# A change to a kernel

A Trainium2 kernel in Tile. Each change is traced through the code before it is run; then its result is given, and at the end why.

## The inputs

From the reference program:

~~~python
D_MODEL = 1024
BATCH = 1
SEQ = 1024
DEPTH = 1
N_META = 16
BLOCK = 128
WINDOW = 128
HEAD_DIM = 64
A_HEADS = D_MODEL // 256
A_V_DIM = 2 * HEAD_DIM
A_WIDTH = A_HEADS * A_V_DIM
B_HEADS = D_MODEL // 128
B_KV_HEADS = max(1, B_HEADS // 4)
B_GROUP = B_HEADS // B_KV_HEADS
B_WIDTH = B_HEADS * HEAD_DIM
D_FF = -(-8 * D_MODEL // (3 * 256)) * 256
EPS = 1e-6
QA_W = A_HEADS * 2 * HEAD_DIM
KA_W = A_HEADS * 2 * HEAD_DIM
VA_W = A_WIDTH
QB_W = B_WIDTH
KB_W = B_KV_HEADS * HEAD_DIM
VB_W = B_KV_HEADS * HEAD_DIM
GATE_W = D_MODEL
PROJ_W = QA_W + KA_W + VA_W + QB_W + KB_W + VB_W + 2 * GATE_W
kernel_name = "hybrid_diffattn_swa_gated_encoder"
_drawn_inputs = setup_inputs
def setup_inputs(seed: int = 0) -> dict:
    key = jax.random.key(seed)
    ks = jax.random.split(key, 20)
    def w(k, shape, fan_in):
        return jax.random.normal(k, shape, jnp.float32) * (fan_in ** -0.5)
    def gain(k, shape):
        return 1.0 + 0.02 * jax.random.normal(k, shape, jnp.float32)
    return {
        "x": jax.random.normal(ks[0], (BATCH, SEQ, D_MODEL), jnp.float32),
        "meta_tokens": jax.random.normal(ks[1], (N_META, D_MODEL), jnp.float32),
        "norm_mix": gain(ks[2], (DEPTH, D_MODEL)),
        "w_in": w(ks[3], (DEPTH, D_MODEL, PROJ_W), D_MODEL),
        "lambda_q1": 0.1 * jax.random.normal(ks[4], (DEPTH, HEAD_DIM), jnp.float32),
        "lambda_k1": 0.1 * jax.random.normal(ks[5], (DEPTH, HEAD_DIM), jnp.float32),
        "lambda_q2": 0.1 * jax.random.normal(ks[6], (DEPTH, HEAD_DIM), jnp.float32),
        "lambda_k2": 0.1 * jax.random.normal(ks[7], (DEPTH, HEAD_DIM), jnp.float32),
        "subln_gain": gain(ks[8], (DEPTH, A_V_DIM)),
        "sink_logits": 0.5 * jax.random.normal(ks[9], (DEPTH, B_HEADS), jnp.float32),
        "w_branch_a": w(ks[10], (DEPTH, A_WIDTH, D_MODEL), A_WIDTH),
        "w_branch_b": w(ks[11], (DEPTH, B_WIDTH, D_MODEL), B_WIDTH),
        "w_out": w(ks[12], (DEPTH, D_MODEL, D_MODEL), D_MODEL),
        "norm_ffn": gain(ks[13], (DEPTH, D_MODEL)),
        "w_ff_gate": w(ks[14], (DEPTH, D_MODEL, D_FF), D_MODEL),
        "w_ff_up": w(ks[15], (DEPTH, D_MODEL, D_FF), D_MODEL),
        "w_ff_down": w(ks[16], (DEPTH, D_FF, D_MODEL), D_FF),
        "norm_final": gain(ks[17], (D_MODEL,)),
    }
def setup_inputs(seed=0):
    import zlib
    import numpy as np
    out = dict(_drawn_inputs(seed))
    spreads = {}
    factors = {'norm_mix': 3.231,
     'lambda_k1': 3.904,
     'lambda_q2': 4.143,
     'subln_gain': 6.242,
     'sink_logits': 64.0,
     'norm_ffn': 3.974,
     'norm_final': 8.264}
    for name, (base, spread) in spreads.items():
        noise = np.random.default_rng([zlib.crc32(name.encode()), seed]).standard_normal(out[name].shape)
        drawn = base * np.exp(spread * noise) if base else spread * noise
        out[name] = __import__('jax').numpy.asarray(drawn.astype(out[name].dtype))
    for name, factor in factors.items():
        out[name] = (out[name] * factor).astype(out[name].dtype)
    return out
~~~

## The kernel

This version passes the check below. Parts that the changes do not touch are left out, as marked.

~~~python
from contextlib import ExitStack
from itertools import chain
import concourse.bass as bass
import concourse.tile as tile
from concourse import mybir
from concourse.masks import make_identity
from concourse._compat import with_exitstack
F32 = mybir.dt.float32
F32R = mybir.dt.float32r
BF16 = mybir.dt.bfloat16
I32 = mybir.dt.int32
AF = mybir.ActivationFunctionType
# ... lines 13 to 16 left out
P = 128
S = 1024
D = 1024
NM = 16
L = S + NM
DC = D // P
NT = S // P
# ... lines 24 to 29 left out
EPS = 1e-6
LAMBDA_INIT = 0.2
FAR = 1e32
SC = 5
N_WAIT = 3
PP2 = 2
COMBINE_POOL = (0, 1, 2, 3)
SLOTS = "sgsgsngsgsgstntnt"
SLOTS_LAST = "sgsgsngsgsstntnt"
S_BUFS = (2, 2)
AT_BUFS = 2
# ... lines 41 to 47 stand in the diff
W_BUFS = 2
X_BUFS = 2
T_LAG = 1
V_AT = 2
E_STEPS = 1
# ... lines 53 to 61 stand in the diff
C_QA, C_KA, C_VA, C_QB, C_KB, C_VB, C_GA, C_GB = 0, 512, 1024, 1536, 2048, 2176, 2304, 3328
@with_exitstack
def encoder_block(ctx: ExitStack, tc: tile.TileContext, x, meta, norm_mix, w_in, lq1, lk1, lq2, lk2,
                  subln, sink, w_ba, w_bb, w_o, norm_ffn, w_g, w_u, w_d, norm_final, out, dbg=None):
    nc = tc.nc
    x = x[0]
    out = out[0]
    w_in, w_ba, w_bb, w_o = w_in[0], w_ba[0], w_bb[0], w_o[0]
    w_g, w_u, w_d = w_g[0], w_u[0], w_d[0]
    def f32(ap):
        return ap.bitcast(F32)
    def pool(name, side="left", space=None, bufs=1):
        kw = {} if space is None else {"space": space}
        if space is not DRAM:
            kw["reuse_waits"] = "tile"
        cm = tc.tile_pool(name=name, bufs=bufs, side=side, **kw)
        p = cm.__enter__()
        return p, lambda: cm.__exit__(None, None, None)
# ... lines 80 to 82 left out
    def bank(p, tag, name, bufs):
        return p.tile([P, 512], F32, tag=tag, name=name, bufs=bufs)
    qa_d = [dram.tile([2, P, S], F32, name=f"qa_d{h}") for h in range(AH)]
    ka_d = [dram.tile([2, P, L], F32, name=f"ka_d{h}") for h in range(AH)]
    va_d = [dram.tile([P, 2, 9, P], F32, name=f"va_d{h}") for h in range(AH)]
    g_d = [dram.tile([P, S], F32, name=f"g_d{i}") for i in range(16)]
    ya_d = [dram.tile([P, S], F32, name=f"ya_d{h}") for h in range(4)]
    yb_d = [dram.tile([P, S], F32, name=f"yb_d{h}") for h in range(4)]
# ... lines 91 to 96 left out
    def split(hi, lo, src, lo_eng):
        nc.scalar.activation(hi, src, AF.Copy)
        lo_eng.tensor_tensor(lo, src, f32(hi), ALU.subtract)
    def rstd_of(ss, n, parts, name):
        r = small.tile([P, 1], F32, tag="rstd", name=name)
        nc.gpsimd.tensor_scalar(r[:parts], ss, 1.0 / n, EPS, ALU.mult, ALU.add)
        nc.gpsimd.tensor_tensor(r[:parts], r[:parts], neg_half[:parts, 0:1], ALU.pow)
        return r
    def row(p, src, n, name):
        t = p.tile([P, n], F32, name=name, bufs=1)
        nc.sync.dma_start(t, src.broadcast_to([P, n]))
        return t
    def normed(p, src, parts, gain, name, tag="xn", bufs=2, on_pool=False):
        xn = p.tile([P, D], F32, tag=tag, name=f"xn_{name}", bufs=bufs)
        ss = small.tile([P, 1], F32, tag="ss", name=f"ss_{name}")
        nc.scalar.activation(xn[:parts], src, AF.Square, accum_out=ss[:parts])
        r = rstd_of(ss[:parts], D, parts, f"rstd_{name}")
        if on_pool:
            nc.gpsimd.tensor_scalar(xn[:parts], src, r[:parts], 1.0, ALU.mult, ALU.mult)
            nc.gpsimd.tensor_tensor(xn[:parts], xn[:parts], gain[:parts], ALU.mult)
        else:
            nc.vector.scalar_tensor_tensor(xn[:parts], src, r[:parts], gain[:parts], ALU.mult, ALU.mult)
        return xn
    def transposed(pp, xn, parts, hi, lo, at, name):
        for b in range(2):
            pt = pp(f"ptn_{name}_{b}").rearrange("p (c t) -> p c t", c=4)
            for c in range(4):
                k = 4 * b + c
                nc.tensor.transpose(pt[:, c, :parts], xn[:parts, k * P:(k + 1) * P], ident[:parts, :parts])
            h = hi[:, 4 * b:4 * b + 4, at:at + parts]
            nc.scalar.activation(h, pt[:, :, :parts], AF.Copy)
            nc.vector.tensor_tensor(lo[:, 4 * b:4 * b + 4, at:at + parts], pt[:, :, :parts], f32(h), ALU.subtract)
    acon, close_acon = pool("acon", "right")
    hpool, close_hpool = pool("hpool", "right")
    wpool, close_wpool = pool("wpool", "right")
    stage, close_stage = pool("stage", "right")
    psum2 = None
    psum1, close_psum1 = pool("psum1", space=PSUM)
    def pp_bank(name):
        return bank(psum1, "pp", name, 3 if psum1 is not psum2 else PP2)
    hT_hi = hpool.tile([P, DC, L], F32R, name="hT_hi")
    hT_lo = hpool.tile([P, DC, L], F32R, name="hT_lo")
# ... lines 139 to 144 left out
    def prep(col, name, p=None, lo_eng=None):
        w = wpool.tile([P, DC, P], F32, tag="w", name=f"w_{name}", bufs=2)
        nc.sync.dma_start(w, w_in[:, col:col + P].rearrange("(c p) n -> p c n", p=P))
        p, bufs = (p, 1) if p else (wpool, W_BUFS)
        wh = p.tile([P, DC, P], F32R, tag="wh", name=f"wh_{name}", bufs=bufs)
        wl = p.tile([P, DC, P], F32R, tag="wl", name=f"wl_{name}", bufs=bufs)
        split(wh, wl, w, lo_eng or nc.gpsimd)
# ... lines 152 to 159 left out
    def ensure(n):
        while order and len(prepped) < n:
            col = order.pop(0)
            prepped[col] = prep(col, f"c{col}", lo_eng=nc.vector if col == C_QB else None)
    turning_v = []
    def project_steps(col, chunks, name, evac):
        wh, wl = prepped.pop(col)
        terms = [(wh, hT_hi), (wh, hT_lo), (wl, hT_hi)]
        for at, n in chunks:
# ... lines 169 to 178 left out
        for i, _ in enumerate(project_steps(col, chunks, name, evac)):
# ... lines 180 to 182 left out
    def evac_split(scale, consume):
        def run(ps, at, n):
            st = stage.tile([P, 2, 512], F32R, tag="qk", name="qk_stage", bufs=QK_BUFS)
            hi, lo = st[:, 0, :n], st[:, 1, :n]
# ... lines 187 to 194 left out
    def project_v(col, name, evac):
# ... lines 196 to 198 left out
        def turn():
            for b in range(3):
                nb = 4 if b < 2 else 1
                kp = P if b < 2 else 2 * NM
                pt = pp_bank(f"pv_{name}_{b}").rearrange("p (c t) -> p c t", c=4)
# ... lines 204 to 231 left out
    def vb_evac(pt, k0, nb, kp):
        for g in range(BG):
            src = pt[:, :, 64 * g:64 * g + 64]
            hi = vb[g][:kp, k0:k0 + nb, 0:64]
            lo = vb[g][:kp, k0:k0 + nb, 64:128]
# ... lines 237 to 254 left out
    def attend_b(g, t, qb):
        nm = f"{g}_{t}"
# ... lines 257 to 260 left out
        tb = tbx[:, j0:j0 + nb, :].rearrange("p j k -> p (j k)")
# ... lines 262 to 286 left out
        def finish():
            py = bank(psum1, "by", f"bpy_{nm}", 1)
            blocks = [(k, P, (k - b0) * 144) for k in range(b0, b1)] + [(8, P, (t - b0) * 144 + P)]
            for k, kp, o in blocks:
                pt = bank(psum1, "bt", f"bpt_{nm}_{k}", 2).rearrange("p (r t) -> p r t", r=4)
# ... lines 292 to 295 left out
                lo = tr[:, 1] if k < 8 else tr[:NM, 0]
# ... lines 297 to 326 left out
        tag, bufs = ("vt", 1) if i % 3 == 2 else ("bs", 2)
# ... lines 328 to 343 left out
    for _ in range(15):
# ... lines 345 to 358 left out
    for _ in range(7):
        nc.tensor.matmul(idle, zeros[:, 0:P], zeros, start=True, stop=True)
    q1_h, q1_l = (bpool.tile([P, DC, P], F32R, tag=tag, name=f"{tag}_q1", bufs=1) for tag in ("wh", "wl"))
# ... lines 362 to 387 left out
    early += [(p_kb, DC), (p_q0, DC), (p_q1, DC)]
# ... lines 389 to 391 left out
    norm_x(NT)
# ... lines 393 to 395 left out
    turn_x(NT)
    early += [(p_kb, DC), (p_q0, DC), (p_q1, DC)]
# ... lines 398 to 400 left out
    for i in range(2):
        cols = slice(960 * i, 960 * i + 960)
        it = bpool.tile([P, 960], I32, tag="btr", name=f"it{i}", bufs=4)
        nc.gpsimd.iota(it, [[-1, 960]], base=896 - 960 * i, channel_multiplier=1)
        nc.vector.tensor_copy(dist[:, cols], it)
        neg = bpool.tile([P, 960], F32, tag="btr", name=f"neg{i}", bufs=4)
        nc.vector.tensor_scalar(neg, dist[:, cols], -1.0, None, ALU.mult)
        nc.vector.tensor_tensor(dist[:, cols], dist[:, cols], neg, ALU.max)
    far = bpool.tile([P, 384], F32, tag="btr", name="far", bufs=4)
    win = dist[:, 768:1152]
    nc.vector.tensor_scalar(far, win, 128.5, FAR, ALU.is_gt, ALU.mult)
# ... lines 412 to 421 left out
    nc.vector.tensor_scalar(gsub, gsub, 1.0 - LAMBDA_INIT, None, ALU.mult)
# ... lines 423 to 425 left out
    nc.vector.tensor_scalar(nsink, sinkb, -1.0, None, ALU.mult)
    neglam = acon.tile([P, 1], F32, name="neglam")
    lam_in = bpool.tile([P, 4, HD], F32, tag="by1", name="lam_in", bufs=2)
    for i, v in enumerate((lq1, lk1, lq2, lk2)):
        nc.sync.dma_start(lam_in[:, i, :], v.broadcast_to([P, HD]))
    lam_p = bpool.tile([P, 2, HD], F32, tag="bys", name="lam_p", bufs=1)
    nc.vector.tensor_tensor(lam_p, lam_in[:, 0::2, :], lam_in[:, 1::2, :], ALU.mult)
    lam_s = acon.tile([P, 2], F32, name="lam_s")
    nc.vector.tensor_reduce(lam_s, lam_p, AX.X, ALU.add)
    nc.scalar.activation(lam_s, lam_s, AF.Exp)
    nc.vector.tensor_scalar(neglam, lam_s[:, 1:2], lam_s[:, 0:1], LAMBDA_INIT, ALU.subtract, ALU.subtract)
# ... lines 437 to 439 left out
    def project_a(h):
# ... lines 441 to 448 left out
        def va_evac(pt, k0, nb, kp):
            vs = stage.tile([P, 2, 4, P], F32R, tag="qk", name="va_stage", bufs=QK_BUFS)
            hi, lo = vs[:kp, 0, :nb, :], vs[:kp, 1, :nb, :]
            nc.scalar.activation(hi, pt, AF.Copy)
            nc.vector.tensor_tensor(lo, pt, f32(hi), ALU.subtract)
# ... lines 454 to 457 left out
    def units_b(g, qb, pending=()):
        pending = list(pending)
        for t in range(len(pending), NT):
            if len(pending) > 1:
                pending.pop(0)()
            pending.append(attend_b(g, t, qb))
            if len(pending) > 1:
                pending.pop(0)()
        for p in pending:
            p()
    units_b(0, qb, first_b)
    project_a(0)
    project_a(1)
    qb = new_qb(1)
    project_qb(1, qb)
    units_b(1, qb)
    project_a(2)
    project_a(3)
# ... lines 476 to 486 stand in the diff
            for n, (a, b) in enumerate(((0, 0), (0, 1), (1, 0))):
                nc.tensor.matmul(ps, w[:, a, j, :], src(j, b, tk),
                                 start=(j == 0 and n == 0), stop=(j == 3 and n == 2))
    def gate_steps():
        for i in range(16):
            def g_evac(ps, at, n, i=i):
                st = gstage.tile([P, 512], F32, tag="g", name="gate_stage", bufs=G_BUFS)
                nc.scalar.copy(st, ps)
                nc.sync.dma_start(g_d[i][:, at:at + n], st)
            ensure(1)
            col = (C_GB if i < 8 else C_GA) + (i % 8) * P
            for _ in project_steps(col, Q_CHUNKS, f"g{i}", g_evac):
# ... lines 499 to 501 left out
    gstage, close_stage = pool("gstage", "right")
# ... lines 503 to 508 left out
    def load_a(h):
        p = apool
        qs, ks = [None, None], [None, None]
        for m in (1, 0):
            q = qs[m] = p.tile([P, S], F32R, tag=f"q{m}", name=f"aq{h}_{m}")
# ... lines 514 to 524 left out
    def scores_a(h, t, ld, s):
        slope = 2.0 ** -(2 * (h + 1))
        qs, ks, _ = ld
        nm = f"{h}_{t}"
        mn = small.tile([P, 2, 4], F32, tag="amn", name=f"amn_{nm}")
        dn = small.tile([P, 2], F32, tag="adn", name=f"adn_{nm}")
        u0 = 896 - t * P
        for m in (1, 0):
            s[m] = s0s[t % 2] if m == 0 else apool.tile([P, L], F32, tag="s1", name=f"as1_{nm}", bufs=S_BUFS[1])
            low = far_a
            for i, (k0, n) in enumerate(A_CHUNKS):
                ps = bank(psum2, "sc", f"aps_{nm}_{m}_{k0}", SC)
# ... lines 537 to 539 left out
                parts = [(k0, min(k0 + n, S), dist[:, u0 + k0:u0 + min(k0 + n, S)])]
                if k0 + n > S:
                    parts.insert(0, (S, L, no_dist))
                for j, (a, b, far_by) in enumerate(parts):
                    nc.vector.tensor_tensor_reduce(s[m][:, a:b], ps[:, a - k0:b - k0], far_by, slope, low,
                                                   ALU.add, ALU.min, mn[:, m, i + j:i + j + 1])
                    low = mn[:, m, i + j:i + j + 1]
                if i < 2:
                    yield
            nc.scalar.activation(s[m][:, 0:L], s[m][:, 0:L], AF.Exp, bias=low, scale=-1.0, accum_out=dn[:, m:m + 1])
            nc.vector.reciprocal(dn[:, m:m + 1], dn[:, m:m + 1])
            if m:
                (nc.gpsimd if t % 4 in COMBINE_POOL else nc.vector).tensor_scalar(
                    s[1][:, 0:L], s[1][:, 0:L], dn[:, 1:2], neglam, ALU.mult, ALU.mult)
            yield
        nc.vector.scalar_tensor_tensor(s[0][:, 0:L], s[0][:, 0:L], dn[:, 0:1], s[1][:, 0:L], ALU.mult, ALU.add)
        nc.gpsimd.tensor_copy(s[0][:, L:L + 2 * NM].rearrange("p (a k) -> p a k", a=2),
                              s[0][:, S:L].unsqueeze(1).broadcast_to([P, 2, NM]))
    def transpose_a(h, t, s, at_):
        i = t % 2
        for b in range(3):
            nb = 4 if b < 2 else 1
            kp = P
            pt = bank(psum2, "sc", f"apt_{h}_{t}_{b}", SC).rearrange("p (k t) -> p k t", k=4)
            for j in range(nb):
                k = 4 * b + j
                nc.tensor.transpose(pt[:kp, j, :], s[:, k * P:k * P + kp], ident)
            hi = at_[:kp, 4 * b:4 * b + nb, 0, i * P:(i + 1) * P]
            lo = at_[:, 4 * b:4 * b + nb, 1, i * P:(i + 1) * P] if b < 2 else hi[:NM]
            nc.scalar.activation(hi, pt[:kp, :nb], AF.Copy)
            nc.vector.tensor_tensor(lo, pt[:lo.shape[0], :nb], f32(hi)[:lo.shape[0]], ALU.subtract)
            yield
    def values_a(h, t, v, at_, py):
        cols = slice(t % 4 // 2 * 256, t % 4 // 2 * 256 + 256)
        for part in range(3):
            for k in range(3 * part, 3 * part + 3):
                kp = P
                for j, (a, b) in enumerate(((0, 0), (0, 1), (1, 0)) if k < 8 else ((0, 0),)):
                    nc.tensor.matmul(py[:, cols], v[:kp, a, k, :], at_[:kp, k, b, :],
                                     start=(k == 0 and j == 0), stop=(k == 8))
            yield
    def normed_a(h, c, py):
        nm = f"{h}_{c}"
        ysq = apool.tile([P, 512], F32, tag="ysq", name=f"ysq_{nm}", bufs=1)
        nc.scalar.activation(ysq, py, AF.Square)
        yg = apool.tile([P, 512], F32, tag="yg", name=f"yg_{nm}", bufs=2)
        nc.scalar.activation(yg, py, AF.Copy, scale=gsub)
        yield
        pst = bank(psum2, "sc", f"apst_{nm}", SC)
        for i in range(4):
            nc.tensor.matmul(pst[:, i:i + 1], ysq[:, i * P:(i + 1) * P], ones, start=True, stop=True)
        f = small.tile([P, 4], F32, tag="af", name=f"af_{nm}", bufs=2)
        nc.vector.tensor_scalar(f, pst[:, 0:4], 1.0 / P, EPS, ALU.mult, ALU.add)
        nc.gpsimd.tensor_tensor(f, f, neg_half, ALU.pow)
        for _ in range(N_WAIT):
            yield
        pf = bank(psum2, "sc", f"apf_{nm}", SC)
        for i in range(4):
            nc.tensor.transpose(pf[:, i * P:(i + 1) * P], f[:, i:i + 1].broadcast_to([P, P]), ident)
        nc.vector.tensor_tensor(yg, yg, pf, ALU.mult)
# ... lines 600 to 611 left out
    def later(done):
        h, t, s, at_, v = done
        if t % 4 == 1:
            acc[0] = bank(psum2, "acc", f"apy_{h}_{t}", 1)
# ... lines 616 to 620 left out
    tiles, turning, tail = [], iter(()), []
# ... lines 622 to 624 left out
    for n in range(AH * NT + T_LAG):
        scoring, turning = iter(()), iter(())
        if n < AH * NT:
            h, t = divmod(n, NT)
# ... lines 629 to 634 left out
                at_ = apool.tile([P, 9, 2, 256], F32R, tag="at", name=f"at{h}_{t}", bufs=AT_BUFS)
            s = [None, None]
            tiles.append((h, t, s, at_, ld[2]))
# ... lines 638 to 640 left out
        for what in SLOTS if n < 3 * NT else SLOTS_LAST:
            if what == "s":
                next(scoring, None)
            elif what == "t":
                next(turning, None)
            elif what == "n":
                step_tail()
            else:
                fill(1)
        for _ in scoring:
            pass
        for _ in turning:
            pass
        if n >= T_LAG and tiles[n - T_LAG][1] % 2:
            tail.append(later(tiles[n - T_LAG]))
    n_gates[0] += HOLD
    while tail:
        step_tail()
        fill(3)
# ... lines 660 to 665 stand in the diff
    close_wpool()
    close_hpool()
# ... lines 668 to 674 stand in the diff
    def op_tile(name):
# ... lines 676 to 706 stand in the diff
    def load_ya(half):
        for i in range(2):
# ... lines 709 to 725 stand in the diff
    order_pe.__enter__()
    for o in range(DC):
# ... lines 728 to 782 stand in the diff
    order_f += [(fp, p, i) for fp in range(N_EARLY, NJ) for p in first + rest for i in range(2)]
    nf = len(order_f)
    steps = [("f", s) for s in order_f] + [("d", (p, j)) for p in order_pm for j in range(NJ)]
    a_d = {p: [dram.tile([P, 512], F32, name=f"aop_{p}_{j}") for j in range(NJ)] for p in order_pm}
    ops, prepared, used, loaded, freed = {}, [0], [0], [0], [0]
    def prepare(limit=OP_BUFS):
        while prepared[0] < len(steps):
            kind, s = steps[prepared[0]]
            need = 1 if kind == "f" else 2
            if used[0] + need > limit or (kind == "d" and prepared[0] >= nf + loaded[0]):
# ... lines 793 to 799 left out
    raws, temps, spools = {}, {}, []
    def load_unit(i, fp, ahead=None):
        src = (w_g, w_u)[i]
        if ahead is not None:
            w = ahead.rearrange("p (c n) -> p c n", n=P)
            nc.sync.dma_start(w, src[:, fp * 256:fp * 256 + P].rearrange("(c p) n -> p c n", p=P))
            raws[i, fp, 0], raws[i, fp, 1] = w[:, 0:4], w[:, 4:8]
            return
        for kh in range(2):
            w = raw_tile(f"wf{i}_{fp}_{kh}").rearrange("p (c n) -> p c n", n=256)
            nc.sync.dma_start(w, src[kh * 512:kh * 512 + 512, fp * 256:fp * 256 + 256].rearrange("(c p) n -> p c n", p=P))
            raws[i, fp, kh] = w
    def weights(i, fp, p):
        if (p == 1 and fp) or (p == 6 and fp < N_EARLY):
            load_unit(i, fp, raw_tile(f"wf{i}_{fp}") if p == 1 and fp < N_EARLY else None)
        nm = f"{i}_{fp}_{p}"
        tt = nc.vector.tensor_tensor
        a11, a12 = (raws[i, fp, kh][:, :, 0:P] for kh in range(2))
        a21, a22 = (raws[i, fp, kh][:, :, P:256] for kh in range(2)) if p not in first else (None, None)
        src = {1: a11, 2: a12, 6: a11, 7: a21, 3: a12, 4: a22}.get(p)
        if p == 6:
            s1 = temps[i, fp] = spools[0].tile([P, 4, P], F32, tag="s", name=f"s1_{nm}", bufs=S_TMP)
            tt(s1, a21, a22, ALU.add)
            tt(a21, a11, a21, ALU.subtract)
            tt(a11, s1, a11, ALU.subtract)
        elif p == 5:
            src = temps[i, fp]
        elif p == 3:
            tt(a12, a12, a11, ALU.subtract)
        op = op_tile(f"wop_{nm}").rearrange("p a (c n) -> p a c n", n=P)
        split(op[:, 0], op[:, 1], src, nc.vector if (p in first and 0 < fp < N_EARLY) or (p == 6 and not fp) else nc.gpsimd)
        return op
    wt, late, raws_d = {}, [], {}
    def load_d(p, j):
        ra = raws_d[p, j] = raw_tile(f"ra_{p}_{j}")
        def block(row, col, out):
            r = (2 * j + row) * P
            nc.sync.dma_start(out, w_d[r:r + P, col * 512:col * 512 + 512])
        nc.sync.dma_start(ra[:, 0:512], a_d[p][j])
        if p == 1:
# ... lines 840 to 842 left out
            else:
                missing.append(lambda: block(0, 1, wt["c"][:, j]))
        elif p == 2:
# ... lines 846 to 848 left out
    def ops_pm(p, j):
        nm = f"{p}_{j}"
# ... lines 851 to 853 left out
        def later(*steps):
            late.extend(steps)
        if p == 1:
            right = tmp
            later(lambda: tt(wt["a"][:, j], wt["c"][:, j], tmp, ALU.subtract))
        elif p == 2:
            right = wt["d"][:, j]
            later(lambda: tt(wt["e"][:, j], wt["b"][:, j], wt["a"][:, j], ALU.subtract))
        elif p == 6:
            right = wt["e"][:, j]
            later(lambda: tt(wt["d"][:, j], wt["d"][:, j], wt["e"][:, j], ALU.subtract))
        elif p == 5:
            right = wt["a"][:, j]
            later(lambda: tt(wt["c"][:, j], wt["b"][:, j], wt["c"][:, j], ALU.subtract))
        else:
            right = wt[{3: "b", 7: "c", 4: "d"}[p]][:, j]
        oa, ob = op_tile(f"oa_{nm}"), op_tile(f"ob_{nm}")
        split(oa[:, 0], oa[:, 1], left, nc.gpsimd if p in (7, 3, 4) else nc.vector)
        split(ob[:, 0], ob[:, 1], right, nc.vector)
        if p > 1:
            freed[0] += 1
        else:
            late.append(lambda: freed.__setitem__(0, freed[0] + 1))
        return oa, ob
    def four(t):
        return t.rearrange("p (c t) -> p c t", c=4)
    xns, sums_t, held = {}, {}, {}
    def norm_f(t):
        xn = raw_tile(f"xn_f{t}")
        ss = small.tile([P, 1], F32, tag="ss", name=f"ss_f{t}")
        nc.scalar.activation(xn, h2[t], AF.Square, accum_out=ss)
        r = rstd_of(ss, D, P, f"rstd_f{t}")
        nc.vector.scalar_tensor_tensor(xn, h2[t], r, gffn, ALU.mult, ALU.mult)
        nc.sync.dma_start(h2_d[t], h2[t])
        xns[t] = xn
    def turn_f(t):
        xn = xns.pop(t)
        half, u = divmod(t, 4)
        cols = slice(u * P, u * P + P)
# ... lines 893 to 899 stand in the diff
            pts.append(pt)
            if b or not half:
                op = b22 if half else (b11, b21)[b]
                nc.scalar.activation(op[:, 0, :, cols], pt, AF.Copy)
                nc.vector.tensor_tensor(op[:, 1, :, cols], pt, f32(op[:, 0, :, cols]), ALU.subtract)
            if not half:
                nc.scalar.copy(four(kept[:, b * 512:b * 512 + 512]), pt)
        if not half:
            held[u] = kept
            return
        kept, more = held.pop(u), h2_tile(f"ts_{u}")
        left, low = four(kept[:, 0:512]), four(kept[:, 512:])
        t1, t2 = four(more[:, 0:512]), pts[1]
        nc.vector.tensor_tensor(t1, pts[0], left, ALU.subtract)
# ... lines 914 to 963 stand in the diff
        op, b = ops.pop(("f", (fp, p, i))), b_ops[p]
# ... lines 965 to 976 stand in the diff
            if i == 0:
                c = g[key] = (p_tile if key == "11" and fp < N_EARLY else c_tile)(f"c_{nm}_{key}")
                if other is not None:
                    nc.vector.tensor_tensor(c, src, other, ALU.add)
                    src = c
                nc.scalar.activation(c, src, AF.Silu)
            else:
                if other is not None:
# ... lines 985 to 998 stand in the diff
            result("12", ps, u[6])
        else:
            result("21", ps)
            if i:
                a11, a21, a12, a22 = g["11"], g["12"], g["21"], g["22"]
                nc.sync.dma_start(a_d[1][fp], a11)
                s1, s2, s3, s4 = (c_tile(f"as{k}_{fp}") for k in range(1, 5))
                nc.vector.tensor_tensor(s1, a21, a22, ALU.add)
                nc.sync.dma_start(a_d[4][fp], a22)
                nc.vector.tensor_tensor(s3, a11, a21, ALU.subtract)
                nc.sync.dma_start(a_d[7][fp], s3)
                nc.vector.tensor_tensor(s2, s1, a11, ALU.subtract)
                nc.sync.dma_start(a_d[5][fp], s1)
                nc.sync.dma_start(a_d[6][fp], s2)
# ... lines 1013 to 1031 stand in the diff
    close_spool()
    close_pcopy()
    close_topool()
    close_bops()
    ypool, close_y = pool("ypool2")
    y = ypool.tile([P, NT, D], F32, name="y")
    wtpool, close_wt = pool("wtpool")
    wt.update({n: wtpool.tile([P, NJ, 512], F32, name=f"wd_{n}") for n in "abcde"})
    upool, close_u = pool("upool")
    nfin = upool.tile([P, D], F32, name="nfin")
    order_all = tc.manual_schedule()
    order_all.__enter__()
    for load in missing:
        load()
    sums, sets = {}, {}
    BANKS = {1: 1, 6: 1, 7: 1, 4: 1, 2: 2, 5: 5, 3: 5}
    TARGET = {1: (0, 0), 2: (0, 0), 6: (0, 1), 3: (0, 1), 5: (1, 1), 7: (1, 1), 4: (1, 0)}
    LOADS = {2: (0, 0, 0), 6: (4, 0, 1), 5: (4, 1, 1), 3: (4, 1, 0)}
# ... lines 1050 to 1056 stand in the diff
                nc.tensor.matmul(ps[u], oa[:, a, u * P:(u + 1) * P], ob[:, b, :],
                                 start=(p in (1, 2, 5) and j == 0 and k == 0),
                                 stop=(p in (2, 3, 4) and j == NJ - 1 and k == 2), skip_group_check=True)
    def evict(p, u):
        half, col = TARGET[p]
        t, cols = 4 * half + u, slice(col * 512, col * 512 + 512)
        nc.vector.tensor_tensor(y[:, t, cols], y[:, t, cols], sets[BANKS[p]][u], ALU.add)
        yield
        if p in (2, 3, 7, 4):
            if t not in sums:
                sums[t] = upool.tile([P, 2], F32, name=f"ss_o{t}")
            sq = upool.tile([P, 512], F32, tag="sq", name=f"sq_{t}_{col}", bufs=2)
            nc.scalar.activation(sq, y[:, t, cols], AF.Square, accum_out=sums[t][:, col:col + 1])
# ... lines 1070 to 1073 left out
        if p == 7:
            nc.vector.tensor_tensor(y[:, t, cols], y[:, t, cols], nfin[:, cols], ALU.mult)
            nc.vector.tensor_scalar(sums[t][:, 1:2], sums[t][:, 1:2], D * EPS, None, ALU.add)
# ... lines 1077 to 1079 left out
        o = upool.tile([P, D], F32, tag="o", name=f"o_{t}", bufs=2)
        r = small.tile([P, 1], F32, tag="rstd", name=f"rstd_o{t}")
        nc.vector.tensor_tensor(r, ss[:, 0:1], ss[:, 1:2], ALU.add)
        nc.vector.tensor_scalar(r, r, 1.0 / D, EPS, ALU.mult, ALU.add)
        nc.gpsimd.tensor_tensor(r, r, neg_half[:, 0:1], ALU.pow)
        yield
        for i in range(2):
            at = slice(i * 512, i * 512 + 512)
            nc.vector.scalar_tensor_tensor(o[:, at], y[:, t, at], r, nfin[:, at], ALU.mult, ALU.mult)
        yield
        nc.sync.dma_start(out[t * P:(t + 1) * P, :], o)
    def finish_last(t):
        ss = sums[t]
        r = small.tile([P, 1], F32, tag="rstd", name=f"rstd_o{t}")
        nc.gpsimd.tensor_scalar(r, ss[:, 0:1], ss[:, 1:2], 1.0 / D, ALU.add, ALU.mult)
        nc.gpsimd.tensor_tensor(r, r, neg_half[:, 0:1], ALU.pow)
        yield
        o = upool.tile([P, D], F32, tag="o", name=f"o_{t}", bufs=2)
        nc.vector.scalar_tensor_tensor(o[:, 0:512], y[:, t, 0:512], r, nfin[:, 0:512], ALU.mult, ALU.mult)
# ... lines 1099 to 1106 left out
    for n in range(nf, len(steps)):
        p, j = steps[n][1]
        while late:
            late.pop(0)()
        prepare()
        if p in LOADS:
            at, half, col = LOADS[p]
            if at <= j < at + 4:
                t, cols = 4 * half + j - at, slice(col * 512, col * 512 + 512)
                nc.sync.dma_start(y[:, t, cols], h2_d[t][:, cols])
        if (p, j) == (7, 0):
            nc.sync.dma_start(nfin, norm_final.rearrange("(o n) -> o n", o=1).broadcast_to([P, D]))
        if p == 4 and j >= NJ - STAGGER:
            if j == NJ - 1:
                while running:
                    advance_all()
                for u in range(4):
# ... lines 1124 to 1129 left out
                    running.append(new)
                while running:
                    advance_all()
            continue
# ... lines 1134 to 1136 left out
        if pending and j >= (5 if p == 2 else 1):
            running.append(evict(*pending.pop(0)))
# ... lines 1139 to 1149 left out
def kernel(**inputs):
# ... lines 1151 to 1157 left out
    for name in _INS:
        a = _np.ascontiguousarray(inputs[name])
        arrays[f"in_{name}_dram"] = a
        args.append(nc.dram_tensor(f"in_{name}_dram", a.shape, _mybir.dt.from_np(a.dtype), kind="ExternalInput").ap())
    for i, (shape, dtype) in enumerate(_OUTS):
        dt = _mybir.dt.from_np(_np.dtype(dtype))
        args.append(nc.dram_tensor(f"out_{i}_dram", shape, dt, kind="ExternalOutput").ap())
# ... lines 1165 to 1169 left out
~~~

## The check

Each version is built for the chip and then run in the instruction-level simulator with its race detector on. The run must end, and the outputs must be finite and agree with the reference within bounds. A version can fail by a data race, a semaphore race, a deadlock, NaN or inf, wrong values, a read of memory that it has not written, or a refusal by the build. The simulator fills memory that was never written with NaN and refuses most reads of bytes that still belong to an earlier tile. Tile gives a tile its slot at its first write; tiles of one tag take their slots in the order in which the code first writes them, while other ready work may be reordered; a deadlock over slots is found when the kernel is built. The race detector takes semaphore waits and drains, with what follows from them, as order. Queue order serves between TensorE's matmuls and transposes, except in the row-tile case below; on another engine it does not order a compute instruction's write after an earlier compute instruction's read, whatever the distance. It also counts as data races, when nothing orders them, two engines on one PSUM bank and 32-partition quadrant, reads included; two matmuls from different row tiles of one tiling mode into one bank and quadrant; and two Pool instructions in which different Q7 cores both read or both write the same 16 partitions, the cores being counted from each operand's start partition. A wait on an engine's compute instruction covers its earlier compute instructions. Most reads of SBUF or PSUM bytes last written under another tensor's name are refused, padding included.

## Change 1, to the kernel above

~~~diff
--- before.py
+++ after.py
@@ -41,7 +41,7 @@
 G_BUFS = 3
 HOLD = 36
 GT_BUFS = 4
-WB_BUFS = 5
+WB_BUFS = 7
 G_HEAD = 10
 G_FIRST = 30
 QK_BUFS = 3
@@ -53,9 +53,9 @@
 OP_BUFS = 8
 RING_RAW = 5
 PAD = 96
-P_BUFS = 7
+P_BUFS = 10
 S_TMP = 2
-C_BUFS = 8
+C_BUFS = 16
 STAGGER = 3
 NJ = NF // 2
 SCHED = dict(schedule_with_timeline_sim=True)
@@ -476,11 +476,11 @@
     flush_v()
     close_bpool()
     close_psum1()
-    def branch_w(p, o, src, nme, raw=None):
+    def branch_w(p, o, src, nme, raw=None, low=None):
         w = (raw_tile(f"wbr{nme}_{o}")[:, 0:512] if raw is None else raw).rearrange("p (c n) -> p c n", n=P)
         nc.sync.dma_start(w, src[:, o * P:(o + 1) * P].rearrange("(c p) n -> p c n", p=P))
         wh = p.tile([P, 2, 4, P], F32R, tag="wh", name=f"wbh{nme}_{o}", bufs=WB_BUFS)
-        split(wh[:, 0], wh[:, 1], w, nc.gpsimd)
+        split(wh[:, 0], wh[:, 1], w, low or nc.gpsimd)
         return wh
     def branch_mm(ps, w, src, tk):
         for j in range(4):
@@ -660,6 +660,11 @@
     order_pe.__exit__(None, None, None)
     close_apool()
     fill(1000)
+    bops, close_bops = pool("bops")
+    def half_op(p, name):
+        return p.tile([P, 2, 4, 512], F32R, name=name)
+    def block_pair(i, name, dtype):
+        return bops.tile([P, 2, 4, 512], dtype, tag=f"x{i}", name=name, bufs=1)
     ypool, close_ypool = pool("ypool")
     close_psum2()
     close_stage()
@@ -668,7 +673,9 @@
     close_acon()
     psum3, close_psum3 = pool("psum3", space=PSUM)
     def ps_bank(name):
-        return bank(psum3, "bank", name, 8)
+        return bank(psum3, "bank", name, 6)
+    def ps_bank_t(name):
+        return bank(psum3, "bank_t", name, 2)
     pad, close_pad = pool("pad", "right")
     pad.tile([P, PAD // 4], F32, name="pad")
     ring, close_ring = pool("ring", "right")
@@ -676,31 +683,27 @@
         return ring.tile([P, 2, 512], F32R, tag="op", name=name, bufs=OP_BUFS)
     def raw_tile(name):
         return ring.tile([P, 1024], F32, tag="raw", name=name, bufs=RING_RAW)
-    wos = {}
-    def prep_wo(q, c):
-        w = raw_tile(f"wo_{q}_{c}")[:, 0:512]
-        nc.sync.dma_start(w, w_o[c * P:(c + 1) * P, q * 512:q * 512 + 512])
-        wos[q, c] = op_tile(f"woh_{q}_{c}")
-        split(wos[q, c][:, 0], wos[q, c][:, 1], w, nc.gpsimd)
-    def prep_wo_pair(q, c):
-        w = raw_tile(f"wo_{q}_{c}_2").rearrange("p (c n) -> p c n", c=2)
-        nc.sync.dma_start(w, w_o[c * P:(c + 2) * P, q * 512:q * 512 + 512].rearrange("(c p) n -> p c n", p=P))
-        for i in range(2):
-            wos[q, c + i] = op_tile(f"woh_{q}_{c + i}_2")
-            split(wos[q, c + i][:, 0], wos[q, c + i][:, 1], w[:, i], nc.gpsimd)
-    tb = ypool.tile([P, DC, S], F32, name="tb")
-    ya0pool, close_ya0 = pool("ya0pool")
+    keep, close_keep = pool("keep", "right")
+    a21, a22 = (keep.tile([P, 4, 512], F32, name=f"m_{n}") for n in ("21", "22"))
+    m0, m1, ya0 = block_pair(0, "m0", F32), block_pair(1, "m1", F32), block_pair(2, "ya0", F32R)
+    a11, asum, a12, w11 = m0[:, 0], m0[:, 1], m1[:, 0], m1[:, 1]
+    def merged(o, half):
+        return ((a11, a21), (a12, a22))[o // 4][half][:, o % 4]
+    wopool, close_wo = pool("wopool", "right")
+    w12, w21 = (wopool.tile([P, 4, 512], F32, name=f"w{n}") for n in ("12", "21"))
     ybpool, close_yb = pool("ybpool")
-    first_w = [branch_w(ypool, o, w_bb, "b", tb[:, 2, o * 512:o * 512 + 512]) for o in range(2)]
+    first_w = [branch_w(ypool, o, w_bb, "b", raw) for o, raw in enumerate((a11[:, 2], asum[:, 0]))]
     yb_t = []
     for j in range(4):
-        nc.sync.dma_start(tb[:, 4 + j, :], yb_d[j])
+        raws_b = a12[:, j], w11[:, j]
+        for h in range(2):
+            nc.sync.dma_start(raws_b[h], yb_d[j][:, h * 512:h * 512 + 512])
         yb_t.append(ybpool.tile([P, 2, S], F32R, name=f"yb{j}"))
         if j % 2:
             for h in range(2):
                 cols = slice(h * 512, h * 512 + 512)
                 for k in (j - 1, j):
-                    split(yb_t[k][:, 0, cols], yb_t[k][:, 1, cols], tb[:, 4 + k, cols], nc.vector)
+                    split(yb_t[k][:, 0, cols], yb_t[k][:, 1, cols], (a12, w11)[h][:, k], nc.vector)
     def yb(j, b, tk):
         return yb_t[j][:, b, tk]
     ya_t, raw_ya = {}, {}
@@ -709,17 +712,37 @@
             raw_ya[half, i] = raw_tile(f"raw_ya{half}_{i}")
             for k in range(2):
                 nc.sync.dma_start(raw_ya[half, i][:, k * 512:k * 512 + 512], ya_d[2 * i + k][:, half * 512:half * 512 + 512])
-    def split_ya(half, j, p):
-        ya_t[half, j] = p.tile([P, 2, 512], F32R, name=f"ya{half}_{j}")
-        split(ya_t[half, j][:, 0], ya_t[half, j][:, 1], raw_ya[half, j // 2][:, j % 2 * 512:j % 2 * 512 + 512], nc.vector)
+    def split_ya(half, j):
+        hi, lo = (ya0[:, b, j] for b in range(2)) if half == 0 else (ya_t[j][:, b] for b in range(2))
+        split(hi, lo, raw_ya[half, j // 2][:, j % 2 * 512:j % 2 * 512 + 512], nc.vector)
     def ya(j, b, tk):
-        return ya_t[tk.start // 512, j][:, b]
+        return ya_t[j][:, b] if tk.start else ya0[:, b, j]
+    tt_v = nc.vector.tensor_tensor
+    t2, obpools = [None, None], {}
+    rights, lefts = {}, {}
+    def right_o(p, j):
+        if p == 6:
+            src = t2[j // 2][:, j % 2 * 512:j % 2 * 512 + 512]
+        else:
+            src = {1: w11, 2: w21, 5: w11, 3: obpools.get("w22"), 7: w12, 4: w21}[p][:, j]
+        i = (1, 2, 6, 5, 3, 7, 4).index(p) % 2
+        ob = rights[p, j] = obpools[i].tile([P, 2, 512], F32R, tag="ob_o", name=f"ob_o{p}_{j}", bufs=4)
+        split(ob[:, 0], ob[:, 1], src, nc.vector)
+    def left_o(p, j):
+        oa = lefts[p, j] = op_tile(f"oa_o{p}_{j}")
+        split(oa[:, 0], oa[:, 1], {1: a11, 2: a12, 6: asum, 5: a11, 3: a12}[p][:, j], nc.vector)
+    def left_t(p, u):
+        oa = lefts[p, u] = op_tile(f"oa_o{p}_{u}").rearrange("p a (c n) -> p a c n", n=P)
+        split(oa[:, 0], oa[:, 1], {7: a21, 4: a22}[p][:, :, u * P:(u + 1) * P], nc.vector)
+    obpools[0] = wopool
+    def load_wo(w, row, col):
+        nc.sync.dma_start(w, w_o[row * 512:row * 512 + 512, col * 512:col * 512 + 512].rearrange("(c p) n -> p c n", p=P))
     def gated(i, o, half, w, src):
         tk = slice(half * 512, half * 512 + 512)
         gt = ypool.tile([P, 512], F32, tag="gt", name=f"gt_{i}_{o}_{half}", bufs=GT_BUFS)
         nc.sync.dma_start(gt, g_d[8 * i + o][:, tk])
         nc.scalar.activation(gt, gt, AF.Sigmoid)
-        ps = ps_bank(f"ppa_{o}_{half}_{i}")
+        ps = (ps_bank_t if half else ps_bank)(f"ppa_{o}_{half}_{i}")
         branch_mm(ps, w, src, tk)
         return gt, ps, tk
     order_pe = tc.manual_schedule(engines={mybir.EngineType.PE})
@@ -728,55 +751,63 @@
         w = first_w[o] if o < 2 else branch_w(ypool, o, w_bb, "b")
         for half in range(2):
             gt, ps, tk = gated(0, o, half, w, yb)
-            nc.vector.tensor_tensor(tb[:, o, tk], gt, ps, ALU.mult)
+            nc.vector.tensor_tensor(merged(o, half), gt, ps, ALU.mult)
         if o in (1, 5):
             load_ya(o // 4)
+        if 3 <= o < 6:
+            load_wo(*((w11, 0, 0), (w12, 0, 1), (w21, 1, 0))[o - 3])
+        if o >= 4:
+            right_o(1, o - 4)
+            tt_v(w11[:, o - 4], w12[:, o - 4], w11[:, o - 4], ALU.subtract)
         if o == 6:
-            ws_a = {0: branch_w(ypool, 0, w_ba, "a")}
+            ws_a = {0: branch_w(ypool, 0, w_ba, "a", None, nc.vector)}
         if 2 <= o < 6:
-            split_ya(0, o - 2, ya0pool)
+            split_ya(0, o - 2)
     close_yb()
     yapool, close_ya = pool("yapool")
     for j in range(4):
-        split_ya(1, j, yapool)
-    mpool, close_mpool = pool("mpool", "right")
-    mT = mpool.tile([P, DC, 2, S], F32R, name="mT")
-    gffn = row(mpool, norm_ffn, D, "gffn")
-    first_f = [mpool.tile([P, 1024], F32, name=f"first_f{i}") for i in range(2)]
-    order_a = [(o, h) for b in range(0, DC, 4) for h in range(2) for o in range(b, b + 4)]
+        ya_t[j] = yapool.tile([P, 2, 512], F32R, name=f"ya1_{j}")
+        split_ya(1, j)
+    obpools[1], close_ob = pool("obpool", "right")
+    order_a = [(o, 0) for o in range(6)] + [(0, 1), (6, 0), (1, 1), (7, 0)] + [(o, 1) for o in range(2, DC)]
     for n, (o, half) in enumerate(order_a):
         if o not in ws_a:
-            ws_a[o] = branch_w(ypool, o, w_ba, "a")
+            ws_a[o] = branch_w(ypool, o, w_ba, "a", None, nc.vector)
         gt, ps, tk = gated(1, o, half, ws_a[o], ya)
         nc.vector.tensor_tensor(gt, gt, ps, ALU.mult)
-        nc.gpsimd.tensor_tensor(gt, gt, tb[:, o, tk], ALU.add)
-        split(mT[:, o, 0, tk], mT[:, o, 1, tk], gt, nc.vector)
-        if n >= 8:
-            prep_wo(0, n - 8)
+        nc.gpsimd.tensor_tensor(merged(o, half), gt, merged(o, half), ALU.add)
+        if 4 <= n < 8:
+            right_o(2, n - 4)
+            left_o(1, n - 4)
+        elif 10 <= n < 14:
+            left_o(2, n - 10)
+        if n in (6, 8, 10, 11):
+            tt_v(a21[:, o], a11[:, o], a21[:, o], ALU.subtract)
+        if n == 10:
+            w22 = obpools["w22"] = block_pair(2, "m2", F32)[:, 0]
+            load_wo(w22, 1, 1)
+        if n >= 12:
+            j = n - 12
+            tt_v(asum[:, j], a22[:, j], a21[:, j], ALU.subtract)
+            tt_v(a11[:, j], asum[:, j], a11[:, j], ALU.add)
     close_ya()
-    close_ya0()
     close_ypool()
-    bops, close_bops = pool("bops")
     h2pool, close_h2 = pool("h2pool")
-    def half_op(p, name):
-        return p.tile([P, 2, 4, 512], F32R, name=name)
+    late_pool, close_late = pool("late_pool")
     def h2_tile(name):
         return h2pool.tile([P, D], F32, tag="h2", name=name, bufs=NT)
-    b11, b21, b22 = (half_op(bops, n) for n in ("b11", "b21", "b22"))
     h2 = []
     for t in range(NT):
         h2.append(h2_tile(f"h2_{t}"))
         nc.sync.dma_start(h2[t], x[t * P:(t + 1) * P, :])
+    gffn = row(late_pool, norm_ffn, D, "gffn")
+    first_f = [late_pool.tile([P, 1024], F32, name=f"first_f{i}") for i in range(2)]
     h2_d = [dram.tile([P, D], F32, name=f"h2_d{t}") for t in range(NT)]
-    def out_mm(ps, t, q, c):
-        for n, (a, b) in enumerate(((0, 0), (0, 1), (1, 0))):
-            nc.tensor.matmul(ps, mT[:, c, a, t * P:(t + 1) * P], wos[q, c][:, b],
-                             start=(c == 0 and n == 0), stop=(c == DC - 1 and n == 2))
-    def out_add(ps, t, q):
+    def out_add(t, q, ps):
         cols = slice(q * 512, q * 512 + 512)
         nc.vector.tensor_tensor(h2[t][:, cols], h2[t][:, cols], ps, ALU.add)
     first, rest, order_pm = (1, 2), (6, 5, 7, 3, 4), (1, 2, 6, 5, 7, 3, 4)
-    N_EARLY = 3
+    N_EARLY, N_KEPT = 4, 2
     order_f = [(0, p, i) for p in first for i in range(2)]
     order_f += [(fp, p, i) for fp in range(1, N_EARLY) for i in range(2) for p in first]
     order_f += [(fp, p, i) for fp in range(N_EARLY) for p in rest for i in range(2)]
@@ -893,7 +924,7 @@
         pts = []
         kept = None if half else h2_tile(f"kept_{u}")
         for b in range(2):
-            pt = four(ps_bank(f"ptn_f{t}_{b}"))
+            pt = four(ps_bank_t(f"ptn_f{t}_{b}"))
             for c in range(4):
                 k = 4 * b + c
                 nc.tensor.transpose(pt[:, c, :], xn[:, k * P:(k + 1) * P], ident)
@@ -914,50 +945,91 @@
         nc.vector.tensor_tensor(t2, t2, t1, ALU.subtract)
         nc.vector.tensor_tensor(left, t2, left, ALU.subtract)
         nc.vector.tensor_tensor(low, low, t2, ALU.subtract)
-        if u < 2:
-            nc.scalar.copy(four(more[:, 512:]), t2)
-            t2 = four(more[:, 512:])
+        nc.scalar.copy(four(more[:, 512:]), t2)
+        t2 = four(more[:, 512:])
         sums_t[u] = {5: t1, 6: t2, 7: left, 4: low}
     for i in range(2):
         load_unit(i, 0, first_f[i])
-    for q, g in ((0, 0), (1, 0), (1, 1)):
-        pss = [ps_bank(f"po_{q}_{t}") for t in range(4 * g, 4 * g + 4)]
-        for c in range(DC):
-            for i in range(4):
-                out_mm(pss[i], 4 * g + i, q, c)
-            if (q, g) == (0, 0):
-                prep_wo(1, c)
-            elif g:
-                if c % 2:
-                    prep_wo_pair(0, c - 1)
-                if 2 <= c < 6:
-                    turn_f(c - 2)
-        for i in range(4):
-            out_add(pss[i], 4 * g + i, q)
-            if (q, g) == (1, 0):
-                norm_f(i)
-    for t in range(4, NT):
-        ps = ps_bank(f"po_0_{t}_2")
-        for c in range(DC):
-            out_mm(ps, t, 0, c)
-        out_add(ps, t, 0)
-        norm_f(t)
-        if t > 5:
-            turn_f(t - 2)
+    for j in range(4):
+        if j % 2 == 0:
+            t2[j // 2] = raw_tile(f"t2_{j}")
+        tt_v(t2[j // 2][:, j % 2 * 512:j % 2 * 512 + 512], w22[:, j], w11[:, j], ALU.subtract)
+    order_t = ((7, 0), (7, 1), (7, 2), (4, 0), (7, 3), (4, 1), (4, 2), (4, 3))
+    steps_o = [(p, j) for p in (1, 2, 6, 5, 3) for j in range(4)]
+    set1 = [ps_bank(f"po_1_{u}") for u in range(4)]
+    set2 = [(ps_bank, ps_bank_t)[u // 2](f"po_2_{u}") for u in range(4)]
+    sets_o = {1: set1, 2: set2, 6: set1}
+    def product_o(p, j, u):
+        oa, ob = lefts[p, j], rights[p, j]
+        for k, (a, b) in enumerate(((0, 0), (0, 1), (1, 0))):
+            nc.tensor.matmul(sets_o[p][u], oa[:, a, u * P:(u + 1) * P], ob[:, b, :],
+                             start=(p in (1, 5) and j == 0 and k == 0),
+                             stop=(p in (2, 3) and j == 3 and k == 2), skip_group_check=True)
+    def product_t(p, u):
+        oa = lefts[p, u]
+        for j in range(4):
+            for a, b in ((0, 0), (0, 1), (1, 0)):
+                nc.tensor.matmul(set1[u], oa[:, a, j, :], rights[p, j][:, b, :], start=False,
+                                 stop=(p == 4 and j == 3 and a == 1), skip_group_check=True)
+    def ahead(n):
+        if n + 8 < 20:
+            p, j = steps_o[n + 8]
+            right_o(p, j)
+            left_o(p, j)
+        else:
+            right_o((7, 4)[n // 4 - 3], n % 4)
+            left_t(*order_t[n - 12])
+    for n, (p, j) in enumerate(steps_o):
+        if (p, j) == (5, 0):
+            sets_o[5] = sets_o[3] = [(ps_bank, ps_bank_t)[u // 2](f"po_5_{u}") for u in range(4)]
+        last = p in (5, 3) and j == 3
+        if p in (5, 3) and j == 2:
+            continue
+        for u in range(4):
+            for k in (2, 3) if last else (j,):
+                product_o(p, k, u)
+            if (p, j) == (1, 3):
+                nc.scalar.copy(set2[u], set1[u])
+            elif j == 3:
+                out_add(u + 4 * (p == 5), int(p > 2), sets_o[p][u])
+                if p == 3:
+                    norm_f(u)
+        for k in (n - 1, n) if last else (n,):
+            ahead(k)
+            if 4 <= k < 8:
+                tt_v(a12[:, k - 4], a12[:, k - 4], asum[:, k - 4], ALU.subtract)
+            elif 8 <= k < 12:
+                tt_v(w12[:, k - 8], w22[:, k - 8], w12[:, k - 8], ALU.subtract)
+            elif 12 <= k < 16:
+                tt_v(w21[:, k - 12], w21[:, k - 12], t2[(k - 12) // 2][:, k % 2 * 512:k % 2 * 512 + 512], ALU.subtract)
+    TURN_O = {2: 0, 3: 1, 4: 2, 5: 3, 6: 4}
+    b11, b21, b22 = (block_pair(i, n, F32R) for i, n in enumerate(("b11", "b21", "b22")))
+    for n, (p, u) in enumerate(order_t):
+        product_t(p, u)
+        out_add(4 + u, int(p == 7), set1[u])
+        if p == 4:
+            norm_f(4 + u)
+        if n in TURN_O:
+            turn_f(TURN_O[n])
     prepare(2 * 2)
-    close_mpool()
+    close_late()
+    close_ob()
+    close_wo()
+    close_keep()
     topool, close_topool = pool("topool", "right")
     t_ops = {p: half_op(topool, f"t_{p}") for p in (5, 6, 7, 4)}
     b_ops = {1: b11, 2: b21, 3: b22, **t_ops}
     pcopy, close_pcopy = pool("pcopy", "right")
+    sp, close_spool = pool("spool", "right")
+    spools.append(sp)
     cpools = []
     def p_tile(name):
         return pcopy.tile([P, 512], F32, tag="pc", name=name, bufs=P_BUFS)
     def c_tile(name):
         return cpools[0].tile([P, 512], F32, tag="c", name=name, bufs=C_BUFS) if cpools else p_tile(name)
-    def split_t(u):
+    def split_t(u, ps_):
         cols = slice(u * P, u * P + P)
-        for p in (6, 5, 7, 4):
+        for p in ps_:
             split(t_ops[p][:, 0, :, cols], t_ops[p][:, 1, :, cols], sums_t[u][p], nc.vector)
     st = {}
     def product_f(fp, p, i):
@@ -965,12 +1037,15 @@
         u = st.setdefault((i, fp), {})
         nm = f"{i}_{fp}"
         which = {1: "b1", 6: "b1", 7: "b1", 4: "b1", 2: "b2", 5: "b3", 3: "b3"}[p]
-        if p in (1, 2, 5):
-            u[which] = ps_bank(f"pg_{nm}_{p}")
+        late = N_KEPT <= fp < N_EARLY
+        if p in (1, 5) or (late and p == 6):
+            u[which] = (ps_bank_t if p == 5 else ps_bank)(f"pg_{nm}_{p}")
         ps = u[which]
+        if late and p == 6:
+            nc.scalar.copy(ps, u[1])
         for c in range(4):
             for n, (x, y) in enumerate(((0, 0), (0, 1), (1, 0))):
-                nc.tensor.matmul(ps, op[:, x, c, :], b[:, y, c, :], start=(p in (1, 2, 5) and c == 0 and n == 0),
+                nc.tensor.matmul(ps, op[:, x, c, :], b[:, y, c, :], start=(p in (1, 5) and c == 0 and n == 0),
                                  stop=(p in (4, 2, 3) and c == 3 and n == 2), skip_group_check=True)
         g = st.setdefault(("c", fp), {})
         def result(key, src, other=None):
@@ -985,14 +1060,16 @@
                     nc.vector.tensor_tensor(other, src, other, ALU.add)
                     src = other
                 nc.vector.tensor_tensor(g[key], g[key], src, ALU.mult)
-        if p in (1, 5):
-            u[p] = p_tile(f"p{p}_{nm}")
-            nc.scalar.copy(u[p], ps)
-        elif p == 6:
-            u[p] = p_tile(f"u2_{nm}")
+        if p == 1:
+            u["b2"] = ps if late else ps_bank(f"pg_{nm}_2")
+            if late:
+                u[1] = p_tile(f"p1_{nm}")
+            nc.scalar.copy(u[1] if late else u["b2"], ps)
+        elif p in (5, 6):
+            u[p] = c_tile(f"p{p}_{nm}")
             nc.scalar.copy(u[p], ps)
         elif p == 2:
-            result("11", ps, u[1])
+            result("11", ps)
         elif p == 7:
             result("22", ps, u[5])
         elif p == 3:
@@ -1013,19 +1090,18 @@
                 nc.vector.tensor_tensor(s4, a12, s2, ALU.subtract)
                 nc.sync.dma_start(a_d[2][fp], a12)
                 nc.sync.dma_start(a_d[3][fp], s4)
-    TURN, SPLIT = {0: 6, 2: 7}, {0: (0, 1), 1: (2,), 3: (3,)}
+    TURN = {0: 5, 2: 6, 4: 7}
+    SPLIT = {2: (0, (6, 5)), 3: (1, (6, 5)), 5: (2, (6, 5)), 7: (3, (6, 5))} | {8 + u: (u, (7, 4)) for u in range(4)}
     for n in range(nf):
         prepare()
         if n in TURN:
             turn_f(TURN[n])
-        for u in SPLIT.get(n, ()):
-            split_t(u)
-            if u == 3:
-                close_h2()
-                sp, close_spool = pool("spool")
-                spools.append(sp)
-                cp, close_cpool = pool("cpool")
-                cpools.append(cp)
+        if n in SPLIT:
+            split_t(*SPLIT[n])
+        if n == 11:
+            close_h2()
+            cp, close_cpool = pool("cpool")
+            cpools.append(cp)
         product_f(*steps[n][1])
         used[0] -= 1
     close_cpool()
@@ -1050,7 +1126,7 @@
     def product_d(p, j, us_):
         oa, ob = ops["d", (p, j)]
         if BANKS[p] not in sets:
-            sets[BANKS[p]] = [ps_bank(f"pd_{p}_{u}") for u in range(4)]
+            sets[BANKS[p]] = [(ps_bank_t if BANKS[p] > 1 and u > 1 else ps_bank)(f"pd_{p}_{u}") for u in range(4)]
         ps = sets[BANKS[p]]
         for u in us_:
             for k, (a, b) in enumerate(((0, 0), (0, 1), (1, 0))):
~~~

### Trace

1. Hunks in order.
 - Constants: `WB_BUFS` 7, `P_BUFS` 10, `C_BUFS` 16.
 - `branch_w` takes the engine of the low part.
 - `bops` opens earlier on the left, with tags x0, x1 and x2 of 16 KiB each.
 - PSUM: tag `bank` 6, tag `bank_t` 2.
 - `tb`, `mT` and the `wos` tiles go; `keep`, `wopool`, `obpool`, `m0`, `m1` and `ya0` come. Half 0 of `ya`, `yb` staging and gating move onto them.
 - The output projection becomes seven block products (sets `set1`, `set2`, and a set for 5 and 3).
 - `N_EARLY` 4, `N_KEPT` 2; `turn_f` uses `bank_t`.
 - `product_f` seeds PSUM with `nc.scalar.copy`; turn and split times move; `product_d` takes two banks from each tag for sets 2 and 5.

2. Algebra. `merged` puts channels 0-511 in `a11`/`a21` and the rest in `a12`/`a22`, the second index being the token half. At n = 6, 8, 10, 11 (o = 0, 1, 2, 3, half 1) `a21` becomes S3 = A11-A21. At n = 12..15, `asum` = A22-S3 = S2 and `a11` = S2+A11 = S1. In the product loop `a12` = A12-S2 = S4. On the right, `w11` becomes T1 = W12-W11, `t2` = W22-T1, `w12` = W22-W12, `w21` = W21-T2 (minus T4).

3. Outputs. `set2` = P1+P2 goes to h2[u] column 0. `set1` = P1+P6 goes to h2[u] column 1, and P5+P3 is added there later. P5 at j == 3 goes to h2[4+u] column 1, then `set1` with P7 is added. `set1` with product 4 (negative T4) goes to h2[4+u] column 0. All four blocks are right. `norm_f(u)` follows product 3, and `norm_f(4+u)` follows product 4 after product 7, so every row is complete when read.

4. Are values overwritten before their reader? `left_o(1, n-4)` runs at n = 4..7, before `a11` changes at n = 12. `left_o(2, n-10)` reads `a12` blocks finished at n = 4, 5, 7, 9. `ahead(0..3)` makes product 6 from S2, `ahead(4..7)` product 5 from S1, and `ahead(8..11)` product 3 from S4, made at k = 4..7. `right_o(7, ·)` comes at 12..15, after `w12` changed at 8..11, and `right_o(4, ·)` at 16..19, after `w21` changed. `right_o(1, o-4)` stands before the line that turns `w11` into T1. The order is consistent.

5. Shared tags. `yb` staging in `a12` and `w11` is split before `load_wo(w11)` at o = 3 and before `merged(4, 0)`. `first_w` raws sit in `a11[:, 2]` and `asum[:, 0]`; the first `a11[:, 2]` result comes at o = 2. `m2` reuses x2 at n = 10; the last half-0 read of `ya0` is n = 9. `b11`, `b21`, `b22` come after the last reads of `m0`, `m1`, `w22` (n at most 11). The unwritten half of `m2` is never read.

6. Slots. Op ring: eight lefts for products 1 and 2; each `ahead(n)` takes the slot of the product just done, and the skipped j == 2 steps call `ahead` for both after both products. `ob_o` has four slots in each of two pools, alternating by product, so product 6 reuses product 1's slots, and so on. `wh`: o = 0..5 live is 6; (0,1) frees one before o = 6; 7 suffice. Raw: two `t2` tiles end at k = 15, before `xn_f0..3`; at entry to the FFN `xn_f5..7` plus two weight tiles make 5, and `turn_f(5)` frees one before the next. No cycle appears.

7. PSUM slots. `set1` 4 plus two of `set2` fill `bank`; the other two fill `bank_t`. The set for 5 and 3 takes what product 2's eviction frees. `turn_f(0)` waits for product 3's eviction, which stands earlier. FFN: fp 0 and 1 keep four `bank` tiles, leaving two; the late ones take one at a time. Product 5 takes two `bank_t`, freed by product 3. `product_d` again needs 4+2 and 2.

8. Does a ScalarE-seeded bank accumulate? The Trainium skill's PSUM page says that such writes leave the bits alone, and that a matmul without `first_mm` overwrites where a bit is clear. So the previous TensorE user of each bank must leave all 512 columns set. The gated matmuls, sixteen per tag, write 512 columns on 128 partitions. Transposes could clear the bits of other columns, but `turn_f` draws on `bank_t` only, where FFN product 5 starts with `start=True`. `set2[2:]` on `bank_t` comes before any `turn_f`. The two `bank` slots of `set2` are safe if the gated tiles visited all six; the slot choice is not printed, so a small doubt stays. From `set1` and `set2` on, all six hold full-width matmuls.

9. Late FFN blocks. Product 1 is copied to `u[1]`, product 2 adds in the same bank, and at p == 6 a new bank is seeded from `u[1]`. For others `u["b2"]` is seeded from `ps`, so `result("11", ps)` needs no second operand. p tiles: four `u[1]` plus four `g["11"]` = 8 of 10. c tiles per fp: 4 + 4 + 4 = 12 of 16. `cpools` exists from n = 11 and the first `c_tile` call is at n = 16.

10. Turned sums: `turn_f(4)` in `TURN_O`, then 5, 6, 7 at n = 0, 2, 4; splits at 2, 3, 5, 7 follow each, and 8..11 finish before `close_h2`. `t2` is copied to SBUF for all u, so no PSUM is held. `first_f` is last read by `prepare(4)` (fp 0, products 1 and 2), before `close_late`.

11. Space, KiB. Old peak: ypool 60 + ya0 16 + ya 16 + ring 52 + mpool 76 = 220 (225280 bytes) plus common parts. New branch phase: bops 48 + ypool 36 + yb 32 + ring 52 + keep 16 + wopool 32 = 216; later ya 16 + obpool 16 replace yb, again 216. Product phase: 48 + 32 + 12 + 52 + 16 + 32 + 16 = 208. FFN: 48 + 32 + 52 + 64 + 20 + 4 = 220, and with cpool 32 in place of h2 again 220 = 225280 bytes, equal to a total that already fits. Pools close last-in first-out on each side.

12. Engines: Pool touches only SBUF in the `merged` add; the PSUM copies are ScalarE on fp32; matmul operands are F32R splits as before. The in-place VectorE writes are tile dependencies that receive waits.

13. Weighing: no certain fault was found. The riskiest access is the `start=False` matmul onto `set2` after `nc.scalar.copy(set2[u], set1[u])`; the full-width gated matmuls in `branch_mm` with `start=(j == 0 and n == 0)` set the bits that it needs. Next come the exact space and the rounding of the seven-product form. The forecast is a pass.

Verdict before the run: it passes the check (chance of passing: 78 in 100).

### Result

The version passed the check. It also gave the right result on a Trainium2 chip.

## Why change 1 passed

A near version deadlocked:

~~~text
DeadlockException: Deadlock detected!
Tile pd_2_2_11909 (needed by I-11917, InstMatmult from kernel.py::1133) is waiting for a slot of tag 'bank' of pool 'psum3' (bufs=6); all of that tag's slots are held by pd_1_0_11645, pd_1_1_11646, pd_1_2_11647, pd_1_3_11648, pd_2_0_11907, pd_2_1_11908.
Tile oa_2_4_11924 (needed by I-11926, InstActivation from kernel.py::98) is waiting for a slot of tag 'op' of pool 'ring' (bufs=8); all of that tag's slots are held by oa_2_0_11823, oa_2_1_11850, oa_2_2_11873, oa_2_3_11896, ob_2_0_11824, ob_2_1_11851, ob_2_2_11874, ob_2_3_11897.
[cut]
~~~

From that version to this one:

~~~diff
--- before.py
+++ after.py
@@ -1127,5 +1127,5 @@
         oa, ob = ops["d", (p, j)]
         if BANKS[p] not in sets:
-            sets[BANKS[p]] = [ps_bank(f"pd_{p}_{u}") for u in range(4)]
+            sets[BANKS[p]] = [(ps_bank_t if BANKS[p] > 1 and u > 1 else ps_bank)(f"pd_{p}_{u}") for u in range(4)]
         ps = sets[BANKS[p]]
         for u in us_:
~~~

The easiest place to break is the split of eight PSUM banks into `bank(psum3, "bank", name, 6)` and `bank(psum3, "bank_t", name, 2)`. The final product loop needs eight live banks. Set 1 is kept across products 1, 6, 7 and 4, and set 2 is open beside it, four each. In the kernel before the change one tag of 8 held both, so plain `ps_bank` calls were enough.

The near version kept those calls under the new split. Its message shows tag `bank` (bufs=6) held by `pd_1_0` to `pd_1_3` plus `pd_2_0` and `pd_2_1`, with `pd_2_2` waiting. Set 1 could be freed only by products behind the stuck one in the manual order. The wait for `oa_2_4` follows: all eight `op` slots hold operands of product 2, whose matmuls cannot finish.

This version allocates with `(ps_bank_t if BANKS[p] > 1 and u > 1 else ps_bank)`. Set 1 takes four of `bank`; the second set takes two of `bank` and both of `bank_t`. That is 6 and 2 exactly. Set 5, used by products 5 and 3, takes the places that product 2's eviction frees. The output projection divides its sets alike, through `(ps_bank, ps_bank_t)[u // 2]`. The slot counts come from the code, and the rule that a tile waits for a slot of its own tag from the message.

The trace in hindsight. Step 7 decided it, with "`product_d` again needs 4+2 and 2", though step 13 ranked the seeded banks as riskier. Recounted: the slots of steps 6, 7 and 9, and the 216, 208 and 220 KiB of step 11. Step 8 left a doubt, resting on unprinted slot choice, whether the gated matmuls had set the bits on both `bank` slots of `set2`. The simulator pass and the right result on the chip settle it for this build. They also settle that the space fits.

To carry over. When one PSUM tag is split into several, recount the live tiles per tag at every allocation site, including loops far from the edit, because a free slot in one tag does not serve a tile of another.
